# A change to a kernel

A Trainium2 kernel in raw Bass. Each change is traced through the code before it is run; then its result is given, and at the end why.

## The inputs

From the reference program:

~~~python
D_MODEL = 1024
BATCH = 1
SEQ = 1024
DEPTH = 1
DEC_BATCH = 8
DEC_SEQ = 1
PAST_LEN = 1024
PAGE_SIZE = 128
DIL_GROUPS = ((128, 1), (512, 4), (2048, 16))
N_GROUPS = len(DIL_GROUPS)
HEADS_PER_GROUP = 4
ATT_HEADS = N_GROUPS * HEADS_PER_GROUP
ATT_HEAD_DIM = 64
ATT_WIDTH = ATT_HEADS * ATT_HEAD_DIM
ATT_OUT_WIDTH = HEADS_PER_GROUP * ATT_HEAD_DIM
ALIBI_EXP = 8.0
DN_HEADS = 4
DN_HEAD_DIM = 128
DN_WIDTH = DN_HEADS * DN_HEAD_DIM
DN_CONV = 4
DN_CHUNK = 64
DT_MIN = 1e-3
DT_MAX = 1e-1
D_FF = 2816
FFN_CONV = 3
DEEPNORM_ALPHA = (2 * DEPTH) ** 0.25
DEEPNORM_BETA = (8 * DEPTH) ** -0.25
LN_EPS = 1e-5
RMS_EPS = 1e-6
OFF_DN_QKV = 3 * ATT_WIDTH
OFF_DN_Z = OFF_DN_QKV + 3 * DN_WIDTH
OFF_DN_BETA = OFF_DN_Z + DN_WIDTH
OFF_DN_A = OFF_DN_BETA + DN_HEADS
OFF_GATE = OFF_DN_A + DN_HEADS
IN_WIDTH = OFF_GATE + 2 * D_MODEL
kernel_name = 'hybrid_dilated_attn_gated_deltanet_convffn_deepnorm_step'
~~~

The reference program's inputs, by name, type and shape:

~~~text
x_prompt: float32 [1, 1024, 1024]
x_sample: float32 [8, 1, 1024]
cache_kv_w128: float32 [1, 8, 128, 2, 4, 64]
cache_kv_w512: float32 [1, 8, 512, 2, 4, 64]
cache_kv_w2048: float32 [1, 8, 1024, 2, 4, 64]
state_dn_conv: float32 [1, 8, 3, 1536]
state_dn_S: float32 [1, 8, 4, 128, 128]
state_ffn_conv: float32 [1, 8, 2, 2816]
w_in: float32 [1, 1024, 6408]
w_dn_conv: float32 [1, 4, 1536]
dn_a_log: float32 [1, 4]
dn_dt_bias: float32 [1, 4]
dn_onorm_w: float32 [1, 128]
w_att_out: float32 [1, 256, 1024]
w_dn_out: float32 [1, 512, 1024]
w_o: float32 [1, 1024, 1024]
ln1_g: float32 [1, 1024]
ln1_b: float32 [1, 1024]
w_up: float32 [1, 1024, 5632]
w_ffn_conv: float32 [1, 3, 2816]
b_ffn_conv: float32 [1, 2816]
w_down: float32 [1, 2816, 1024]
ln2_g: float32 [1, 1024]
ln2_b: float32 [1, 1024]
~~~

## The kernel

This version passes the check below. Parts that the changes do not touch are left out, as marked.

~~~python
import numpy as np
import concourse.bass as bass
from concourse import mybir
from contextlib import ExitStack
F32 = mybir.dt.float32
F32R = mybir.dt.float32r
ALU = mybir.AluOpType
ACT = mybir.ActivationFunctionType
AX = mybir.AxisListType
P = 128
D_MODEL, SEQ, SAMPLES = 1024, 1024, 8
D_FF = 2816
# ... lines 13 to 15 left out
DN_H, DN_D = 4, 128
TOK = SEQ + SAMPLES
THIRDS = 3
TW = TOK // THIRDS
# ... lines 20 to 51 left out
SPOTS, SPOT = 4, TW // 4
PAIRS = KT // 2
# ... lines 54 to 61 left out
def third(j):
    return slice(j * TW, (j + 1) * TW)
def build(nc, I, O):
    ctx = ExitStack()
    with ctx:
        def sem(name):
            return ctx.enter_context(nc.semaphore(name))
        def held(stack, name, shape, dt=F32):
            return stack.enter_context(nc.sbuf_tensor(name, shape, dt))
# ... lines 71 to 80 left out
        ident = cst[:, C_ID:C_ID + P]
# ... lines 82 to 160 left out
        late = ExitStack()
        with late:
            hh = held(late, "hh", [P, THIRDS, KT, TW], F32R)
            hl = held(late, "hl", [P, THIRDS, KT, TW], F32R)
            acc = held(late, "acc", [P, KT, TOK])
            ab = held(late, "ab", [P, 2 + TOK])
            cc = held(late, "cc", [P, TOK])
            gl = held(late, "gl", [P, TOK])
# ... lines 169 to 175 stand in the diff
            dwh = held(part, "dwh", [P, KT - 1, PIECES[-1] * P], F32R)
            dwl = held(part, "dwl", [P, KT - 1, PIECES[-1] * P], F32R)
            dws = held(part, "dws", [P, KT - 3, PIECES[-1] * P])
        U = ctx.enter_context(nc.psum_tensor("U", [P, 3, 512], F32))
        B34 = ctx.enter_context(nc.psum_tensor("B34", [P, 2, 512], F32))
        B56 = ctx.enter_context(nc.psum_tensor("B56", [P, 2, 512], F32))
# ... lines 182 to 202 left out
        small_step = sem("small_step")
        sample_rows = sem("sample_rows")
        samp_in, samp_pe, samp_act, samp_dve = sem("samp_in"), sem("samp_pe"), sem("samp_act"), sem("samp_dve")
        dcst_in, dn_in, z_in, att_in = sem("dcst_in"), sem("dn_in"), sem("z_in"), sem("att_in")
        used = sem("used")
        gates_in = [sem("gates_in0"), sem("gates_in1")]
        merged, m_high, m_low, acc_in = sem("merged"), sem("m_high"), sem("m_low"), sem("acc_in")
        ln_sq, ln_sum, ln_stat, ln_var, ln_root, ln_mean, ln_wide, ln_cent, ln_aff, h_high, h_low, ln_step = (
            sem(n) for n in ("ln_sq", "ln_sum", "ln_stat", "ln_var", "ln_root", "ln_mean", "ln_wide", "ln_cent", "ln_aff",
                             "h_high", "h_low", "ln_step"))
        fstate_in, f_zero, a_taken, f_step, f_gelu, f_prod, f_high, f_low = (
            sem(n) for n in ("fstate_in", "f_zero", "a_taken", "f_step", "f_gelu", "f_prod", "f_high", "f_low"))
        y_stored, ftail_stored = sem("y_stored"), sem("ftail_stored")
        last_in = [sem(f"last_in{n}") for n in range(3)]
        ds_in, ds_pe, ds_act, ds_dve, ds_scaled, ds_prod, ds_new, ds_o = (
            sem(n) for n in ("ds_in", "ds_pe", "ds_act", "ds_dve", "ds_scaled", "ds_prod", "ds_new", "ds_o"))
        half_set = sem("half_set")
# ... lines 220 to 256 left out
        class Steps:
            def __init__(self, eng, s):
                self.eng, self.s, self.base, self.n = eng, s, 0, 0
            def item(self, index, per):
                self.base, self.n, self.per = index * per, 0, per
            def link(self, ins):
                self.n += 1
                ins.then_inc(self.s, 1)
                self.eng.wait_ge(self.s, self.base + self.n)
# ... lines 266 to 321 left out
        def tiles():
            u = U_GATE + EARLY
            for i, n in enumerate(BESIDE_TILE):
# ... lines 325 to 341 left out
            return tuple(h[:, f // 2 - 1].rearrange("p k t -> p (k t)")[:, c] for h in (hh, hl))
        def last_slices():
            for j in range(THIRDS):
# ... lines 345 to 350 stand in the diff
            for n in LAST_SUMS.get(s, (s - 1,)):
                SUMMED[n] = s
        def two(q):
            return slice(2 * q, 2 * q + 2)
        def ffn_tiles(eng, f0, n):
            if f0 == 0:
                yield from peeled(0, 2)
                yield from pairs(eng, 2, n - 2)
            else:
# ... lines 360 to 365 stand in the diff
            for n in PIECES:
                yield n, f0, u0, before
                f0, u0, before = f0 + n, u0 + 2 * n + KT, before + 3 * KT
        block = ctx.enter_context(nc.Block())
        @block.sync
        def _(sp):
# ... lines 372 to 454 left out
            def decays(t):
                sp.dma_start(ET[:].rearrange("p h q -> p (h q)"), g_scr[t:t + 1, :].to_broadcast([P, DN_H * P])).then_inc(
# ... lines 457 to 510 left out
            def x_of(f, n):
                sp.dma_start(acc[:, bass.ds(f, n), :], I["xT"][:, bass.ds(f, n), :]).then_inc(acc_in, 16)
# ... lines 513 to 543 left out
            for j in range(THIRDS):
                for q in range(PAIRS):
                    sp.wait_ge(ln_aff, (THIRDS + j) * PAIRS + q + 1)
                    sp.dma_start(O["y"][:, two(q), third(j)], acc[:, two(q), third(j)]).then_inc(y_stored, 16)
            sp.wait_ge(y_stored, 16 * THIRDS * PAIRS)
# ... lines 549 to 551 left out
        def _(pool):
            def low(u, par):
                pool.wait_ge(w_hi, u + 1)
                nc.gpsimd.tensor_tensor(wl[:, par, :], stage[:, par, :], wh[:, par, :].bitcast(F32),
                                        ALU.subtract).then_inc(w_lo, 1)
# ... lines 557 to 587 left out
            def root(ln, j):
                pool.wait_ge(ln_var, ln * THIRDS + j + 1)
                nc.gpsimd.tensor_tensor(lst[0:SPOT, j, 8:12], lst[0:SPOT, j, 4:8], mhalf[0:SPOT, 0:SPOTS], ALU.pow).then_inc(
                    ln_root, 1)
            def h_lows(j, q):
                pool.wait_ge(h_high, j * PAIRS + q + 1)
                nc.gpsimd.tensor_tensor(hl[:, j, two(q), :], acc[:, two(q), third(j)], hh[:, j, two(q), :].bitcast(F32),
                                        ALU.subtract).then_inc(h_low, 1)
# ... lines 596 to 598 left out
            for f in range(2, KT):
                a, b = mix_weights(f)
                pool.wait_ge(w_hi, U_MIX + f + 1)
                nc.gpsimd.tensor_tensor(b, stage[:, f % 2, :], a.bitcast(F32), ALU.subtract).then_inc(w_lo, 1)
            root(0, 0)
            root(0, 1)
            low(U_FFN, 0)
            low(U_FFN + 1, 1)
            for q in range(PAIRS):
# ... lines 608 to 610 left out
            root(0, 2)
# ... lines 612 to 614 left out
            for u, par, _ in pairs(pool, U_FFN + 3, U_LAST - U_FFN - 2):
                low(u, 1 - par)
            for u in range(U_LAST + 1, UNITS):
                n = u - U_LAST - 1
                pool.wait_ge(w_hi, u + 1)
                src = stage[:, u % 2, 0:PIECES[-1] * P] if n < 2 else dws[:, n - 2, :]
                nc.gpsimd.tensor_tensor(dwl[:, n, :], src, dwh[:, n, :].bitcast(F32), ALU.subtract).then_inc(w_lo, 1)
            for j in range(THIRDS):
                root(1, j)
        @block.tensor
        def _(pe):
            def products(dst, par, j, ks, x=None, first=True, last=True):
                hi, lo = x or (xh, xl)
                for n, (k, xk) in enumerate(ks):
                    w = slice(k * P, (k + 1) * P)
                    for m, (a, b) in enumerate(((wh, hi), (wl, hi), (wh, lo))):
                        col = b[:, j, xk, :] if hi is hh else b[:, xk, third(j)]
# ... lines 632 to 643 left out
            ba_bank = (B34[0:16, 0, 0:TW], B34[0:16, 1, 0:TW], B56[0:16, 0, 0:TW])
            pe.wait_ge(wba_split, 2)
            for k in range(KT):
# ... lines 647 to 649 left out
                for j in range(THIRDS):
                    nc.tensor.matmul(ba_bank[j], wbr[:, k, :], xh[:, k, third(j)], start=first, stop=False)
                for j in range(THIRDS):
                    nc.tensor.matmul(U[:, j, 0:TW], wh[:, 0, w], xh[:, k, third(j)], start=first, stop=False)
                pe.wait_ge(w_lo, 1)
                for j in range(THIRDS):
                    nc.tensor.matmul(U[:, j, 0:TW], wl[:, 0, w], xh[:, k, third(j)], start=False, stop=False)
                pe.wait_ge(x_lo, k + 1)
                for j in range(THIRDS):
                    ins = nc.tensor.matmul(ba_bank[j], wbr[:, k, :], xl[:, k, third(j)], start=False, stop=last)
                if last:
                    ins.then_inc(ba_rows, 1)
                for j in range(THIRDS):
                    ins = nc.tensor.matmul(U[:, j, 0:TW], wh[:, 0, w], xl[:, k, third(j)], start=False, stop=last)
# ... lines 664 to 679 left out
            for b, par, g, n, prev, kind in blocks_of(pe):
# ... lines 681 to 696 left out
                for j in range(2):
                    ins = nc.tensor.transpose(B7[:, j * P:(j + 1) * P], v_st[:, j, :], ident)
# ... lines 699 to 703 left out
                for slot in range(HPG):
                    for part in range(parts):
                        c = ((slot % 2) * 2 + part) * P
                        ins = nc.tensor.transpose(B56[:, slot // 2, c:c + P], pb[:, slot, part, :], ident)
# ... lines 708 to 720 left out
            def quarter(u, par, j, c):
                if c == 0:
                    pe.wait_ge(taken, u * 3 + (j - 2))
                for m in range(4 * c, 4 * c + 4):
                    a, x = ((wh, xh), (wl, xh), (wh, xl))[m % 3]
                    k = m // 3
                    ins = nc.tensor.matmul(U[:, j, 0:TW], a[:, par, k * P:(k + 1) * P], x[:, k, third(j)],
# ... lines 728 to 824 left out
            for i, u, units in tiles():
# ... lines 826 to 866 left out
                for lv in range(LEVELS):
# ... lines 868 to 877 left out
                    elif lv == LEVELS - 2:
                        for h, n, r, c in quarter_blocks((0, 2)):
                            ins = nc.tensor.matmul(B56[QUARTER[n + 1], 1, c], Lo32[r, h, :], X[r, h, :], start=True,
                                                   stop=True)
                    else:
                        pe.wait_ge(xt_diag, i * 2 + 1)
                        for h in range(DN_H):
                            ins = nc.tensor.matmul(B56[HI, 1, h * HB:(h + 1) * HB], Loff[LO, h, :], Xw[LO, h, :],
# ... lines 886 to 891 left out
                    if lv == 5:
# ... lines 893 to 895 left out
                        for n in range(2):
                            ins = nc.tensor.transpose(B34[:, 0, n * P:(n + 1) * P], ao[:].rearrange(
                                "p h e -> p (h e)")[:, n * P:(n + 1) * P], ident)
# ... lines 899 to 905 left out
                    if lv < LEVELS - 2:
                        for h, n, r, c in quarter_blocks():
                            ins = nc.tensor.matmul(B56[r, 0, c], XTq[r, h, :], Y[r, h, :], start=True, stop=True)
# ... lines 909 to 911 left out
                    elif lv == LEVELS - 2:
                        for h, n, r, c in quarter_blocks((1,)):
                            ins = nc.tensor.matmul(B56[r, 0, c], XTq[r, h, :], Y[r, h, :], start=True, stop=True)
# ... lines 915 to 935 left out
            nc.tensor.matmul(B34[:, 1, 64:128], s64[0:64, 1, 0:1].to_broadcast([64, P]), ident[0:64, 0:64], start=True,
# ... lines 937 to 947 left out
            for n in range(8):
                h, b0 = n // 2, n % 2 * 4
                pe.wait_ge(ds_scaled, n + 1)
                bank = B56[:, n % 2, :]
                nc.tensor.matmul(bank, dcst[:, D_ONE:D_ONE + P], sdv[:, n % 2].rearrange("p i k -> p (i k)"),
                                 start=True, stop=False)
                for i in range(4):
                    col = h * SAMPLES + b0 + i
                    ins = nc.tensor.matmul(bank[:, i * P:(i + 1) * P], s64[:, 4, col:col + 1].to_broadcast([P, P]),
# ... lines 957 to 967 left out
            nc.tensor.matmul(B34[:, 1, 64:96], s64[0:32, 1, 1:2].to_broadcast([32, P]), ident[0:32, 0:32], start=True,
                             stop=True).then_inc(ds_pe, 1)
            beside.rest()
            dbank = (B34[:, 0, :], B34[:, 1, :], B56[:, 0, :])
# ... lines 972 to 980 left out
                    products(dbank[j][:, 0:TW], par, j, [(k, k) for k in range(2, 6)], (oh, ol)).then_inc(slice_done, 1)
            for f in range(2):
                branch(f, f, f == 0)
# ... lines 984 to 990 stand in the diff
                    for w in range(SPOTS):
                        a, c = j * TW + w * SPOT, 8 * j + n * SPOTS + w
# ... lines 993 to 1008 stand in the diff
                pe.wait_ge(w_lo, u + 1)
                products(U[:, j, 0:TW], par, j, ks, parts).then_inc(slice_done, 1)
            def last_later(u, n, before, last, count, read=None):
# ... lines 1012 to 1021 left out
            def mix_products(f, j, s, ks, first=True, last=True):
                a, b = mix_weights(f)
                for k in ks:
                    c = slice(k * P, (k + 1) * P)
                    for m, (w, x) in enumerate(((a, xh), (b, xh), (a, xl))):
                        ins = nc.tensor.matmul(U[:, s % 3, 0:TW], w[:, c], x[:, k, third(j)],
                                               start=first and k == ks[0] and m == 0, stop=last and k == ks[-1] and m == 2)
                return ins
            for f, j, s in mix_slices():
# ... lines 1031 to 1041 left out
                beside = {15: (ln_stats, 0), 16: (ln_stats, 1), 17: (ln_spread, 0), 18: (ln_spread, 1)}.get(s)
# ... lines 1043 to 1053 left out
            def first_tile():
                pe.wait_ge(w_lo, U_FFN + 1)
                for j in range(THIRDS):
# ... lines 1057 to 1060 left out
                    for q in range(PAIRS):
                        pe.wait_ge(h_low, j * PAIRS + q + 1)
                        ffn_slice(OPEN_A[j], 0, j, slice(2 * q, 2 * q + 2), q == 0, q == PAIRS - 1)
# ... lines 1064 to 1120 left out
        def _(act):
# ... lines 1122 to 1124 left out
            act.dma_start(bac[:], I["bac"].to_broadcast([P, 2, DN_H])).then_inc(consts_in, 16)
            def high(u, par):
                act.wait_ge(w_in[par], (u - par) * 8 + 16)
                after(act, slice_done, u * 3 - 3)
                nc.scalar.activation(wh[:, par, :], stage[:, par, :], ACT.Copy).then_inc(w_hi, 1)
            def take(u, j, dst):
                act.wait_ge(slice_done, u * 3 + (j + 1))
                nc.scalar.activation(dst, U[:, j, 0:TW], ACT.Copy).then_inc(taken, 1)
            act.wait_ge(wba_in, 16)
            nc.scalar.activation(wbr[:, :, 0:8], wba[:], ACT.Copy).then_inc(wba_split, 1)
            high(0, 0)
            for k in range(KT):
                act.wait_ge(x_in[k // 2], 16)
                nc.scalar.activation(xh[:, k, :], xraw[:, k, :], ACT.Copy).then_inc(x_hi, 1)
# ... lines 1139 to 1146 left out
            nc.scalar.activation(babuf[:, 2], babuf[:, 0], ACT.Tanh, scale=0.5).then_inc(ba_act, 1)
            nc.scalar.activation(babuf[:, 4], babuf[:, 3], ACT.Exp, scale=-1.0).then_inc(ba_act, 1)
# ... lines 1149 to 1152 left out
            for b, par, g, n, prev, kind in blocks_of(act):
# ... lines 1154 to 1166 left out
                nc.scalar.activation(vtok[:, par, :], B7[:, 0:256], ACT.Copy).then_inc(v_taken, 1)
# ... lines 1168 to 1183 left out
                nc.scalar.activation(dst, src, ACT.Copy).then_inc(pt_taken, 1)
# ... lines 1185 to 1188 left out
                if kind == "dn":
                    act.wait_ge(conv_step, f * CONV_STEPS + CONV_STEPS)
                    nc.scalar.activation(thb[:, 0:SEQ], cb[:, 0:SEQ], ACT.Tanh, scale=0.5).then_inc(conv_tanh, 1)
                elif kind == "z":
                    act.wait_ge(taken, u * 3 + 3)
                    nc.scalar.activation(thb[:], pre[:, par, 3:3 + TOK], ACT.Tanh, scale=0.5).then_inc(conv_tanh, 1)
                    if isinstance(b, int) and b == 2 * BLOCKS + 4:
                        act.wait_ge(conv_step, 12 * CONV_STEPS + SAMPLE_STEPS)
                        nc.scalar.activation(sacc[:, 1], sacc[:, 0], ACT.Tanh, scale=0.5).then_inc(sample_rows, 1)
            def start_unit(u, par):
                high(u + 1, 1 - par)
            def quarter(u, par, j, c):
                if c == 5:
# ... lines 1202 to 1204 left out
                    nc.scalar.activation(gth[:, par, third(j)], U[:, j, 0:TW], ACT.Tanh, scale=0.5).then_inc(taken, 1)
# ... lines 1206 to 1212 left out
            nc.scalar.activation(flat[:, 2048:2304], B7[0:SAMPLES, 0:256], ACT.Copy).then_inc(samp_act, 1)
            act.wait_ge(samp_act, 1)
            nc.scalar.activation(sq[:, :, 0, :], sq[:, :, 0, :], ACT.Copy, scale=HD ** -0.5).then_inc(samp_act, 1)
# ... lines 1216 to 1218 left out
            nc.scalar.activation(qb[:, 2, :], B34[:, 1, 0:256], ACT.Copy).then_inc(samp_act, 1)
# ... lines 1220 to 1229 left out
            nc.scalar.activation(oh[:, 0:2, SEQ:TOK], osp, ACT.Copy).then_inc(ao_high, 1)
# ... lines 1231 to 1236 left out
            nc.scalar.activation(onh[:], cst[:, C_ON:C_ON + 1], ACT.Copy, scale=0.5).then_inc(cf_act, 1)
            nc.scalar.activation(gT[:], B56[0:DN_H * TILES, 0, 0:P], ACT.Copy).then_inc(g_turned, 1)
# ... lines 1239 to 1245 left out
            def decayed_out(t):
                act.wait_ge(ks_done, t + 1)
                after(act, of_low, t)
                for h in range(DN_H):
                    ins = nc.scalar.activation(of[:, h, :], B34[:, 1, h * P:(h + 1) * P], ACT.Identity, bias=0.0,
                                               scale=cf[:, 1, t * DN_H + h:t * DN_H + h + 1])
                ins.then_inc(qs_taken, 1)
            def update_of(t):
                act.wait_ge(u_done, t + 1)
                nc.scalar.activation(us[:], B34[:, 0, :], ACT.Copy, scale=-1.0).then_inc(u_taken, 1)
# ... lines 1256 to 1258 left out
            def out_high(t):
                act.wait_ge(of_ready, t + 1)
                nc.scalar.activation(oh[:, 2:6, t * P:(t + 1) * P], of[:], ACT.Copy).then_inc(of_high, 1)
# ... lines 1262 to 1264 left out
            for i, u, units in tiles():
                beside = Beside(u, u % 2, units, quarter, start_unit)
                f_turn, f_keys, f_mask, f_x, f_level, f_scan = FILLS[units]
                if i < TILES:
                    act.wait_ge(front_done, i * 4 + 1)
                    nc.scalar.activation(sqk[:].rearrange("p h k -> p (h k)"), B7[:, :], ACT.Square, scale=0.5).then_inc(
# ... lines 1271 to 1284 left out
                nc.scalar.activation(sqq[:].rearrange("p h k -> p (h k)"), B56[:, 0, :], ACT.Square, scale=0.5).then_inc(
# ... lines 1286 to 1291 left out
                nc.scalar.activation(X[:], four(B56[:, 0, 0:4 * QB]), ACT.Copy).then_inc(x_taken, 1)
                beside.run(f_x)
                for lv in range(LEVELS):
                    act.wait_ge(y_done, i * LEVELS + (lv + 1))
                    if lv < LEVELS - 1:
                        nc.scalar.activation(Y[:], four(B56[:, 1, 0:4 * QB]), ACT.Copy).then_inc(y_taken, 1)
                    else:
                        nc.scalar.activation(Yw[HI], four(B56[HI, 1, 0:4 * HB]), ACT.Copy).then_inc(y_taken, 1)
                    if lv == LEVELS - 2:
# ... lines 1301 to 1303 left out
                        for n in range(2):
                            nc.scalar.activation(Xw[QUARTER[n], :, n * QB:(n + 1) * QB], X[QUARTER[n]], ACT.Copy)
                        for n in (2, 3):
                            ins = nc.scalar.activation(XTf[QUARTER[n], :, n * QB:(n + 1) * QB], XTq[QUARTER[n]], ACT.Copy)
                        ins.then_inc(xt_diag, 1)
                        for n in (0, 1):
                            ins = nc.scalar.activation(XTf[QUARTER[n], :, n * QB:(n + 1) * QB], XTq[QUARTER[n]], ACT.Copy)
# ... lines 1311 to 1324 left out
                nc.scalar.activation(oh[:, 0:2, i * P:(i + 1) * P], B34[:, 0, 0:256].rearrange(
                    "p (n k) -> p n k", n=2), ACT.Copy).then_inc(ao_high, 1)
# ... lines 1327 to 1333 left out
            nc.scalar.activation(s64[:, 0, :], sin[:, 0:8, :].rearrange("p h b -> p (h b)"), ACT.Square,
                                 scale=0.5).then_inc(ds_act, 1)
# ... lines 1336 to 1340 left out
            nc.scalar.activation(oh[:, 2:6, SEQ:TOK], sof[:], ACT.Copy).then_inc(of_high, 1)
            def merge_high(f):
                for j in range(THIRDS):
                    act.wait_ge(merged, f * 3 + (j + 1))
                    nc.scalar.activation(xh[:, bass.ds(f, 1), third(j)].squeeze(1), cc[:, third(j)], ACT.Copy,
                                         scale=0.5).then_inc(m_high, 1)
            for f, par, _ in pairs(act, 0, KT):
                high(f + (U_BRANCH + 1), 1 - par)
                merge_high(f)
            def square(f, j, s, count):
                act.wait_ge(used, count)
                dst = power[:, third(j)] if f == 0 else ab[:, s % 3 * TW:(s % 3 + 1) * TW]
                nc.scalar.activation(dst, acc[:, f, third(j)], ACT.Square).then_inc(ln_sq, 1)
            def affine(ln, j, q):
                act.wait_ge(ln_cent, (ln * THIRDS + j) * PAIRS + q + 1)
                for f in (2 * q, 2 * q + 1):
                    g, b = (C_G1, C_B1) if ln == 0 else (C_G2, C_B2)
                    ins = nc.scalar.activation(acc[:, f, third(j)], acc[:, f, third(j)], ACT.Identity,
                                               bias=cst[:, b + f:b + f + 1], scale=cst[:, g + f:g + f + 1])
                ins.then_inc(ln_aff, 1)
                if ln == 0:
                    act.wait_ge(ln_aff, j * PAIRS + q + 1)
                    act.wait_ge(slice_done, MIX_SLICE + 2 * KT + 4 + 2 * j)
                    nc.scalar.activation(hh[:, j, two(q), :], acc[:, two(q), third(j)], ACT.Copy).then_inc(h_high, 1)
            def mix_high(f):
                act.wait_ge(w_in[f % 2], (U_MIX + f - f % 2) * 8 + 16)
                nc.scalar.activation(mix_weights(f)[0], stage[:, f % 2, :], ACT.Copy).then_inc(w_hi, 1)
            def ffn_high(n):
                act.wait_ge(w_in[n], U_FFN * 8 + 16)
                act.wait_ge(slice_done, MIX_SLICE + 2 * KT + n + 1)
                nc.scalar.activation(wh[:, n, :], stage[:, n, :], ACT.Copy).then_inc(w_hi, 1)
# ... lines 1372 to 1374 left out
            for f, j, s in mix_slices():
# ... lines 1376 to 1380 left out
                for pair in MIX_AFFINE.get(s, ()):
                    affine(0, *pair)
            affine(0, 1, 3)
            def open_copy(j):
                act.wait_ge(slice_done, U_FFN * 3 + 2 * j + 1)
                nc.scalar.activation(ab[:, 2 + j * TW:2 + (j + 1) * TW], OPEN_A[j], ACT.Copy).then_inc(a_taken, 1)
            open_copy(0)
            for q in range(PAIRS - 1):
                affine(0, 2, q)
            open_copy(1)
            affine(0, 2, PAIRS - 1)
            open_copy(2)
            for n, f0, u0, before in pieces():
                for p, par, i in ffn_tiles(act, f0, n):
# ... lines 1395 to 1398 left out
                    for j in range(0 if opening(f0, p) else THIRDS):
                        act.wait_ge(slice_done, u * 3 + (j + 1))
                        nc.scalar.activation(ab[:, 2 + j * TW:2 + (j + 1) * TW], U[:, j, 0:TW], ACT.Copy).then_inc(
# ... lines 1402 to 1407 left out
                    for j in range(THIRDS):
                        act.wait_ge(f_prod, F * 3 + (THIRDS + j + 1))
                        nc.scalar.activation(xh[:, bass.ds(p, 1), third(j)].squeeze(1), cc[:, third(j)],
                                             ACT.Copy).then_inc(f_high, 1)
# ... lines 1412 to 1416 left out
            for u in range(U_LAST + 1, UNITS):
# ... lines 1418 to 1422 left out
                src = stage[:, u % 2, 0:PIECES[-1] * P] if n < 2 else dws[:, n - 2, :]
                nc.scalar.activation(dwh[:, n, :], src, ACT.Copy).then_inc(w_hi, 1)
            act.wait_ge(f_low, FT)
# ... lines 1426 to 1432 stand in the diff
                affine(1, 2, q)
        @block.vector
        def _(dve):
            nc.vector.memset(pre[:, 0, 0:3], 0.0).then_inc(zeroed, 1)
            nc.vector.memset(pre[:, 1, 0:3], 0.0).then_inc(conv_out, 1)
# ... lines 1438 to 1440 left out
            nc.vector.tensor_tensor(wbr[:, :, 8:16], wba[:], wbr[:, :, 0:8].bitcast(F32), ALU.subtract).then_inc(
                wba_split, 1)
            for k in range(KT):
                dve.wait_ge(x_hi, k + 1)
                nc.vector.tensor_tensor(xl[:, k, :], xraw[:, k, :], xh[:, k, :].bitcast(F32),
                                        ALU.subtract).then_inc(x_lo, 1)
            dve.wait_ge(ba_rows, 1)
            for j in range(THIRDS):
                src = (B34[0:16, 0, 0:TW], B34[0:16, 1, 0:TW], B56[0:16, 0, 0:TW])[j]
                ins = nc.vector.tensor_copy(cb[0:16, third(j)], src)
# ... lines 1451 to 1461 left out
            st.link(nc.vector.tensor_tensor(babuf[:, 1], babuf[:, 1], bac[:, 1, :].unsqueeze(1).to_broadcast(
# ... lines 1463 to 1472 left out
            st.link(nc.vector.scalar_tensor_tensor(babuf[:, 1], babuf[:, 1], -1.0, bac[:, 0, :].unsqueeze(1)
                                                   .to_broadcast([P, 9, DN_H]), ALU.mult, ALU.mult))
# ... lines 1475 to 1479 left out
            def sample_conv():
                tap = lambda i: cst[:, C_DNW:C_FFW].rearrange("p (f i) -> p f i", i=4)[:, :, i].unsqueeze(2).to_broadcast(
# ... lines 1482 to 1487 left out
            for b, par, g, n, prev, kind in blocks_of(dve):
# ... lines 1489 to 1493 left out
                for dst, tile, scale in ((q_st[:], 0, HD ** -0.5), (k_st[:, par], 2, 1.0)):
                    ins = nc.vector.tensor_scalar(packed(dst, g), cols(qkv[:, t + tile:t + tile + 2, 0:SEQ], g, n),
                                                  scale, None, ALU.mult)
# ... lines 1497 to 1595 left out
            nc.vector.tensor_tensor(ol[:, 0:2, SEQ:TOK], B34[:, 1, 0:2 * SAMPLES].rearrange("p (n b) -> p n b", n=2),
                                    oh[:, 0:2, SEQ:TOK].bitcast(F32), ALU.subtract).then_inc(ao_low, 1)
# ... lines 1598 to 1600 left out
            nc.vector.tensor_tensor(cf[:, 3, 0:32], B7[:, 32:64], cf[:, 0, 0:32], ALU.subtract).then_inc(cf_dve, 1)
# ... lines 1602 to 1656 left out
            def residual(t):
# ... lines 1658 to 1660 left out
                nc.vector.tensor_tensor(heads4(us[:]), heads4(us[:]), vp[:, t % 2], ALU.subtract).then_inc(r_ready, 1)
# ... lines 1662 to 1681 left out
            def out_low(t):
                dve.wait_ge(of_high, t + 1)
                nc.vector.tensor_tensor(ol[:, 2:6, t * P:(t + 1) * P], of[:], oh[:, 2:6, t * P:(t + 1) * P].bitcast(F32),
                                        ALU.subtract).then_inc(of_low, 1)
            decay_rows(0)
            for i, _, _ in tiles():
# ... lines 1688 to 1705 left out
                for lv in range(LEVELS):
# ... lines 1707 to 1709 left out
                    if lv < LEVELS - 1:
                        dve.wait_ge(z_done, i * (LEVELS - 1) + (lv + 1))
                        if lv < LEVELS - 2:
                            nc.vector.tensor_tensor(X[:], X[:], four(B56[:, 0, 0:4 * QB]), ALU.add).then_inc(x_added, 1)
                        else:
                            r = QUARTER[1]
                            nc.vector.tensor_copy(Xw[r, :, 0:QB], four(B56[r, 0, 0:4 * QB])).then_inc(x_added, 1)
# ... lines 1717 to 1728 left out
                    if lv == 0:
# ... lines 1730 to 1735 left out
                        nc.vector.tensor_tensor(amx[:, 1:4, :], abuf[:, :, :, 65], amx[:, 0, :].unsqueeze(1)
                                                .to_broadcast([P, 3, 4]), ALU.subtract).then_inc(ae_ready, 1)
# ... lines 1738 to 1740 left out
                    if lv == 2:
                        dve.wait_ge(ae_exp, i + 1)
                        w3 = amx[:, 1:4, :].unsqueeze(3).to_broadcast([P, 3, 4, 65])
# ... lines 1744 to 1748 left out
                    if lv == 3:
# ... lines 1750 to 1754 left out
                        nc.vector.tensor_tensor(ao[:], abuf[:, 0, :, 0:64], amx[:, 4, :].unsqueeze(2).to_broadcast(
# ... lines 1756 to 1761 left out
                nc.vector.tensor_tensor(ol[:, 0:2, i * P:(i + 1) * P], B34[:, 0, 0:256].rearrange(
                    "p (n k) -> p n k", n=2), oh[:, 0:2, i * P:(i + 1) * P].bitcast(F32), ALU.subtract).then_inc(ao_low, 1)
# ... lines 1764 to 1766 left out
            by_b = lambda ap: ap.unsqueeze(1).to_broadcast([SAMPLES, SAMPLES, DN_H])
            eye8 = ident[0:SAMPLES, 0:SAMPLES].unsqueeze(2).to_broadcast([SAMPLES, SAMPLES, DN_H])
# ... lines 1769 to 1783 left out
            across = lambda ap: ap.unsqueeze(2).to_broadcast([P, 4, P])
# ... lines 1785 to 1788 left out
            def decayed(n):
# ... lines 1790 to 1792 left out
                nc.vector.tensor_tensor(sdv[:, n % 2], same(ident), by(5, 0), ALU.mult).then_inc(ds_scaled, 1)
            decayed(0)
            for n in range(8):
# ... lines 1796 to 1799 left out
                st.link(nc.vector.tensor_tensor(sdv[:, n % 2], heads4(B56[:, n % 2, :]), by(4, 32), ALU.mult))
# ... lines 1801 to 1812 left out
            nc.vector.tensor_tensor(ol[:, 2:6, SEQ:TOK], sof[:], oh[:, 2:6, SEQ:TOK].bitcast(F32),
                                    ALU.subtract).then_inc(of_low, 1)
            dbank = (B34[:, 0, :], B34[:, 1, :], B56[:, 0, :])
            dve.wait_ge(state_stored, 16 * (1 + DN_H))
            dve.wait_ge(of_low, TILES + 1)
            for f, par, i in pairs(dve, 0, KT):
                dve.wait_ge(gates_in[par], (f - par) * 8 + 16)
                after(dve, m_low, f * 3)
                for j in range(THIRDS):
                    dve.wait_ge(slice_done, (f + U_BRANCH) * 3 + (j + 1))
                    nc.vector.scalar_tensor_tensor(cc[:, third(j)], gates[:, par, 0, third(j)], 1.0,
                                                   U[:, j, 0:TW], ALU.add, ALU.mult)
                    dve.wait_ge(merged, f * 3 + j)
                    nc.vector.scalar_tensor_tensor(mt, gates[:, par, 1, third(j)], 1.0,
                                                   dbank[j][:, 0:TW], ALU.add, ALU.mult).then_inc(used, 1)
                    dve.wait_ge(used, f * 3 + (j + 1))
                    nc.vector.tensor_tensor(cc[:, third(j)], cc[:, third(j)], mt, ALU.add).then_inc(merged, 1)
                for j in range(THIRDS):
                    dve.wait_ge(m_high, f * 3 + (j + 1))
                    x = (slice(None), bass.ds(f, 1), third(j))
# ... lines 1833 to 1839 stand in the diff
                dve.wait_ge(used, count)
                a, t, p = acc[:, f, third(j)], total[:, third(j)], power[:, third(j)]
                ls.link(nc.vector.tensor_tensor(t, acc[:, 0, third(j)] if f == 1 else t, a, ALU.add))
                dve.wait_ge(ln_sq, squares)
                ins = nc.vector.tensor_tensor(p, p, ab[:, s % 3 * TW:(s % 3 + 1) * TW], ALU.add)
                if f == KT - 1:
                    ins.then_inc(ln_sum, 1)
                else:
# ... lines 1848 to 1867 stand in the diff
                if s in (15, 16):
                    ln_moments(0, s - 15)
# ... lines 1870 to 1884 stand in the diff
            dve.wait_ge(fstate_in, 16)
            dve.wait_ge(f_zero, 1)
            for n, f0, u0, before in pieces():
                for p, par, i in ffn_tiles(dve, f0, n):
# ... lines 1889 to 1907 left out
                    for j in range(THIRDS):
                        dve.wait_ge(slice_done, u * 3 + (2 * j + 2 if opening(f0, p) else 3 + j + 1))
                        g = OPEN_B[j] if opening(f0, p) else U[:, j, 0:TW]
                        nc.vector.tensor_tensor(cc[:, third(j)], gl[:, third(j)], g, ALU.mult).then_inc(f_prod, 1)
                    dve.wait_ge(f_high, F * 3 + 3)
                    x = (slice(None), bass.ds(p, 1), slice(None))
                    nc.vector.tensor_tensor(xl[x].squeeze(1), cc[:], xh[x].squeeze(1).bitcast(F32),
                                            ALU.subtract).then_inc(f_low, 1)
                if f0 + n == FT:
                    break
                for f, par, i in pairs(dve, 0, KT):
                    for j in range(THIRDS):
                        dve.wait_ge(slice_done, (f + (u0 + 2 * n)) * 3 + (j + 1))
                        a = acc[:, bass.ds(f, 1), third(j)].squeeze(1)
                        nc.vector.scalar_tensor_tensor(a, a, ALPHA if f0 == 0 else 1.0, U[:, j, 0:TW], ALU.mult,
                                                       ALU.add).then_inc(used, 1)
                dve.wait_ge(used, before + 3 * KT)
            for j, f, s in last_slices():
                dve.wait_ge(slice_done, 3 * U_LAST + s + 1)
# ... lines 1927 to 1934 stand in the diff
                for pair in LAST_PAIRS.get(s, ()):
# ... lines 1936 to 1944 stand in the diff
    out = {}
    xs = np.concatenate([g("x_prompt")[0], g("x_sample")[:, 0]], 0)
    out["xT"] = np.ascontiguousarray(xs.T.reshape(KT, P, TOK).transpose(1, 0, 2))
# ... lines 1948 to 1963 left out
    for i in range(KT):
        put(win, 0, KT, OFF_GATE + i * P)
        put(win, 0, KT, OFF_GATE + D_MODEL + i * P)
# ... lines 1967 to 1991 left out
    cst[:, C_INV] = 1.0 / D_MODEL
# ... lines 1993 to 2000 left out
    for grp, (win_, d) in enumerate(DIL):
# ... lines 2002 to 2011 left out
    for grp, name in enumerate(("cache_kv_w128", "cache_kv_w512", "cache_kv_w2048")):
# ... lines 2013 to 2038 left out
def gather(r):
    y = r["y"].transpose(2, 1, 0).reshape(TOK, D_MODEL)
# ... lines 2041 to 2059 left out
    ins = {name[3:]: nc.dram_tensor(name, a.shape, mybir.dt.from_np(a.dtype), kind="ExternalInput").ap()
           for name, a in arrays.items()}
# ... lines 2062 to 2066 left out
~~~

## The check

Each version is built for the chip and then run in the instruction-level simulator with its race detector on. The run must end, and the outputs must be finite and agree with the reference within bounds. A version can fail by a data race, a semaphore race, a deadlock, NaN or inf, wrong values, a read of memory that it has not written, or a refusal by the build. The simulator fills memory that was never written with NaN and refuses most reads of bytes that still belong to an earlier tile. The race detector takes semaphore waits and drains, with what follows from them, as order. Queue order serves between TensorE's matmuls and transposes, except in the row-tile case below; on another engine it does not order a compute instruction's write after an earlier compute instruction's read, whatever the distance. It also counts as data races, when nothing orders them, two engines on one PSUM bank and 32-partition quadrant, reads included; two matmuls from different row tiles of one tiling mode into one bank and quadrant; and two Pool instructions in which different Q7 cores both read or both write the same 16 partitions, the cores being counted from each operand's start partition. A wait on an engine's compute instruction covers its earlier compute instructions. Most reads of SBUF or PSUM bytes last written under another tensor's name are refused, padding included.

## Change 1, to the kernel above

~~~diff
--- before.py
+++ after.py
@@ -169,7 +169,8 @@
             fstate = held(late, "fstate", [P, FT, SAMPLES, 2])
             ftails = held(late, "ftails", [P, FT, 10])
             fs_pad = held(late, "fs_pad", [P, 1])
-            lst = held(late, "lst", [P, THIRDS, 16])
+            lst = held(late, "lst", [P, THIRDS, 12])
+            inv = held(late, "inv", [P, P])
             mt = ab[:, 0:TW]
             total, power = cc, gl
         with ExitStack() as part:
@@ -345,6 +346,8 @@
                 for f in range(KT):
                     yield j, f, j * KT + f
         LAST_PAIRS = {13: ((0, 0),), 14: ((0, 1),), 16: ((0, 2), (0, 3)), 19: ((1, 0),), 20: ((1, 1),), 21: ((1, 2),)}
+        LAST_AFFINE = {14: ((0, 0),), 15: ((0, 1),), 17: ((0, 2), (0, 3)), 20: ((1, 0),), 21: ((1, 1),), 22: ((1, 2),)}
+        LN_CENTRED = (PAIRS, THIRDS * PAIRS + PAIRS)
         LAST_SUMS = {5: (0, 1), 6: (2, 3), 7: (4, 5), 8: (6, 7), 15: (14, 15), 16: (), 22: (21, 22), 23: (23,)}
         SUMMED = {}
         for s in range(5, 3 * KT):
@@ -360,6 +363,7 @@
                 yield from pairs(eng, 0, n)
         def opening(f0, p):
             return f0 == 0 and isinstance(p, int) and p == 0
+        LN_BANKS = ((B34[:, 0, :], B34[:, 1, :]), (B56[:, 0, :], B56[:, 1, :]), (B34[:, 0, :], B34[:, 1, :]))
         OPEN_A, OPEN_B = (U[:, 0, 0:TW], U[:, 2, 0:TW], U[:, 0, 0:TW]), (U[:, 1, 0:TW], B7[:, 0:TW], U[:, 2, 0:TW])
         def pieces():
             f0, u0, before = 0, U_FFN, 3 * (U_FFN - U_BRANCH)
@@ -984,7 +988,7 @@
             for f, par, _ in pairs(pe, 2, KT - 2):
                 branch(f, par, False)
             pe.wait_ge(m_low, 3 * KT - 3)
-            spread = ((B34[:, 0, :], B34[:, 1, :]), (B56[:, 0, :], B56[:, 1, :]), (B34[:, 0, :], B34[:, 1, :]))
+            spread = LN_BANKS
             def ln_stats(ln, j):
                 pe.wait_ge(ln_sum, ln * THIRDS + j + 1)
                 for n, src in enumerate((total, power)):
@@ -993,16 +997,15 @@
                         ins = nc.tensor.matmul(B7[0:SPOT, c:c + 1], src[:, a:a + SPOT], cst[:, C_INV:C_INV + 1],
                                                start=True, stop=True)
                 ins.then_inc(ln_stat, 1)
+                if j == 2:
+                    pe.wait_ge(ln_cent, LN_CENTRED[ln])
+                nc.tensor.matmul(spread[j][0][:, 0:TW], inv[:], total[:, third(j)], start=True, stop=True).then_inc(ln_mean, 1)
             def ln_spread(ln, j):
-                if j == 2:
-                    pe.wait_ge(ln_cent, ln * THIRDS * PAIRS + PAIRS)
-                for n, ready in enumerate((ln_root, ln_mean)):
-                    pe.wait_ge(ready, ln * THIRDS + j + 1)
-                    for w in range(SPOTS):
-                        c = 8 + n * SPOTS + w
-                        ins = nc.tensor.matmul(spread[j][n][:, w * SPOT:(w + 1) * SPOT],
-                                               lst[0:SPOT, j, c:c + 1].to_broadcast([SPOT, P]), ident[0:SPOT, 0:SPOT],
-                                               start=True, stop=True)
+                pe.wait_ge(ln_root, ln * THIRDS + j + 1)
+                for w in range(SPOTS):
+                    ins = nc.tensor.matmul(spread[j][1][:, w * SPOT:(w + 1) * SPOT],
+                                           lst[0:SPOT, j, 8 + w:9 + w].to_broadcast([SPOT, P]), ident[0:SPOT, 0:SPOT],
+                                           start=True, stop=True)
                 ins.then_inc(ln_wide, 1)
             def from_used(u, par, j, n, parts, ks):
                 pe.wait_ge(used, n)
@@ -1426,7 +1429,7 @@
             for j, f, s in last_slices():
                 n = s if f < 4 else max(s, SUMMED[s - 3] + 1)
                 square(f, j, s, LAST_USED - 3 * KT + n + 1)
-                for pair in LAST_PAIRS.get(s - 1, ()):
+                for pair in LAST_AFFINE.get(s, ()):
                     affine(1, *pair)
             affine(1, 1, PAIRS - 1)
             for q in range(PAIRS):
@@ -1833,7 +1836,7 @@
                     nc.vector.scalar_tensor_tensor(xl[x].squeeze(1), cc[:, third(j)], 0.5, xh[x].squeeze(1).bitcast(F32),
                                                    ALU.mult, ALU.subtract).then_inc(m_low, 1)
             ls = Steps(dve, ln_step)
-            spread = ((B34[:, 0, :], B34[:, 1, :]), (B56[:, 0, :], B56[:, 1, :]), (B34[:, 0, :], B34[:, 1, :]))
+            spread = LN_BANKS
             def ln_sums(f, j, s, count, squares):
                 if f == 0:
                     return
@@ -1848,20 +1851,24 @@
                     ls.link(ins)
             def ln_moments(ln, j):
                 dve.wait_ge(ln_stat, ln * THIRDS + j + 1)
-                mean, var, scratch = lst[0:SPOT, j, 0:4], lst[0:SPOT, j, 4:8], lst[0:SPOT, j, 12:16]
+                mean, var, scratch = lst[0:SPOT, j, 0:4], lst[0:SPOT, j, 4:8], lst[0:SPOT, j, 8:12]
                 ls.link(nc.vector.tensor_copy(lst[0:SPOT, j, 0:8], B7[0:SPOT, 8 * j:8 * j + 8]))
                 ls.link(nc.vector.tensor_tensor(scratch, mean, mean, ALU.mult))
                 nc.vector.scalar_tensor_tensor(var, var, LN_EPS, scratch, ALU.add, ALU.subtract).then_inc(ln_var, 1)
-            def ln_means(ln, j):
-                dve.wait_ge(ln_root, ln * THIRDS + j + 1)
-                nc.vector.tensor_tensor(lst[0:SPOT, j, 12:16], lst[0:SPOT, j, 0:4], lst[0:SPOT, j, 8:12],
-                                        ALU.mult).then_inc(ln_mean, 1)
-            def ln_centre(ln, j, q):
+            def spread_of(ln, j, n):
+                return spread[j][n][:, 0:TW].unsqueeze(1).to_broadcast([P, 2, TW])
+            def ln_shift(ln, j, q):
+                dve.wait_ge(ln_mean, ln * THIRDS + j + 1)
+                a = acc[:, two(q), third(j)]
+                ls.link(nc.vector.tensor_tensor(a, a, spread_of(ln, j, 0), ALU.subtract))
+            def ln_scale(ln, j, q):
                 dve.wait_ge(ln_wide, ln * THIRDS + j + 1)
                 a = acc[:, two(q), third(j)]
-                r, m = (bank[:, 0:TW].unsqueeze(1).to_broadcast([P, 2, TW]) for bank in spread[j])
-                ls.link(nc.vector.tensor_tensor(a, a, r, ALU.mult))
-                nc.vector.tensor_tensor(a, a, m, ALU.subtract).then_inc(ln_cent, 1)
+                nc.vector.tensor_tensor(a, a, spread_of(ln, j, 1), ALU.mult).then_inc(ln_cent, 1)
+            def ln_centre(ln, j, q):
+                ln_shift(ln, j, q)
+                ln_scale(ln, j, q)
+            nc.vector.memset(inv[:], 1.0 / D_MODEL)
             dve.wait_ge(acc_in, 16 * (KT - 1))
             for f, j, s in mix_slices():
                 dve.wait_ge(slice_done, MIX_SLICE + s + 1)
@@ -1870,15 +1877,12 @@
                 a = acc[:, f, third(j)]
                 nc.vector.scalar_tensor_tensor(a, a, ALPHA, U[:, s % 3, 0:TW], ALU.mult, ALU.add).then_inc(used, 1)
                 ln_sums(f, j, s, MIX_USED + s + 1, s + 1)
-                if s in (15, 16):
-                    ln_means(0, s - 15)
                 for pair in MIX_PAIRS.get(s, ()):
                     ln_centre(0, *pair)
             ln_moments(0, 2)
             ln_centre(0, 1, 3)
             nc.vector.memset(ab[:, 0:2], 0.0).then_inc(f_zero, 1)
             nc.vector.memset(fs_pad[:], 0.0).then_inc(f_prod, THIRDS)
-            ln_means(0, 2)
             for q in range(PAIRS):
                 ln_centre(0, 2, q)
             fs = Steps(dve, f_step)
@@ -1927,8 +1931,6 @@
                 a = acc[:, f, third(j)]
                 if s in (10, 17):
                     ln_moments(1, s // 16)
-                if s in (11, 18):
-                    ln_means(1, s // 16)
                 nc.vector.tensor_tensor(a, a, U[:, s % 3, 0:TW], ALU.add).then_inc(used, 1)
                 for n in LAST_SUMS.get(s, (s - 1,) if s > 5 else ()):
                     ln_sums(n % KT, n // KT, n, LAST_USED - 3 * KT + n + 1, THIRDS * KT + n + 1)
@@ -1936,9 +1938,10 @@
                     ln_centre(1, *pair)
             ln_centre(1, 1, PAIRS - 1)
             ln_moments(1, 2)
-            ln_means(1, 2)
             for q in range(PAIRS):
-                ln_centre(1, 2, q)
+                ln_shift(1, 2, q)
+            for q in range(PAIRS):
+                ln_scale(1, 2, q)
 def layout(x):
     f = np.float32
     g = lambda n: np.asarray(x[n])
~~~

### Trace

1. Hunks in order.
   - `lst` shrinks from 16 to 12 columns; new `inv` [P, P] F32 sits at the end of `late` (net +464 bytes).
   - `LAST_AFFINE` and `LN_CENTRED` are new tables.
   - `LN_BANKS` names the B34/B56 bank pairs.
   - `ln_stats` gains the `ln_cent` wait for j == 2 and a mean matmul `inv` × `total[:, third(j)]` into `spread[j][0]`, incrementing `ln_mean`.
   - `ln_spread` loses the `ln_cent` and `ln_mean` waits and writes only `spread[j][1]`.
   - ACT uses `LAST_AFFINE.get(s)`.
   - DVE: scratch moves to columns 8:12, `ln_means` goes, `ln_shift`/`ln_scale` replace the two-step centre, `inv` gets a memset.
   - The calls to `ln_means` go; the last third runs four shifts, then four scales.

2. Arithmetic. The old form was a·r − mean·r; the new one is (a − mean)·r. TensorE computes `lhsT.T @ rhs`, so with every element of `inv` equal to 1/1024, each output partition holds sum over partitions of `total`/1024. `total` already sums the KT = 8 blocks, so this is the mean over 1024 features, broadcast to 128 partitions. TW = 1032/3 = 344 columns, one bank of 512 fp32. Both operands are F32 in SBUF, like the stats matmuls. 1/1024 is exact. The values agree up to rounding.

3. Who writes `inv` before PE reads it? `nc.vector.memset(inv[:], 1.0 / D_MODEL)` carries no increment. It stands before the mix loop on DVE. PE's `ln_stats` first does `pe.wait_ge(ln_sum, 1)`, and `ln_sum` is incremented by a later DVE add; the check says such a wait covers earlier instructions. All 512 bytes per partition are written under this name, so no stale name remains.

4. Does the memset hit bytes still used under an earlier name? `inv` is last in `late`, so no tensor of `late` shifts apart from the shrink in `lst`; `part` opens after `late` closes and starts where `late` starts. What overlays the top of `late` earlier is left out. At the memset DVE has passed the `slice_done` waits of every branch unit, the last `m_high`, and `state_stored`, so PE's branch reads, ACT's merge copies and the state stores are behind it. No printed line shows a live user of that place. The total space cannot be formed from the printed lines; the tensor sizes grow by 464 bytes.

5. Does the narrower `lst` collide? Scratch is now 8:12, the same columns that Pool's `root` writes. DVE links the square into scratch, then the variance instruction reads it and increments `ln_var`; `root` does `pool.wait_ge(ln_var, ...)` before writing 8:12. For ln = 1, DVE writes scratch again after PE read 8 + w in `ln_spread(0, j)`. DVE waited `ln_wide` ≥ j + 1 in `ln_scale(0, j, q)`, and PE before that waited `ln_root`, which also settles Pool's read of 4:8 and its write. No index reaches 12 or beyond: `8 + w:9 + w` ends at 12 for w = 3.

6. The mean bank is now written earlier, on `ln_sum` instead of `ln_root`. Take ln = 0.
   - j = 0 writes B34 bank 0 and j = 1 writes B56 bank 0. These were `dbank` banks, last read by DVE's merge, which precedes the `ln_sum` increments and whose results were waited on through `used` and `merged`.
   - j = 2 goes back to B34 bank 0. PE waits `LN_CENTRED[0]` = 4 first. The omitted `MIX_PAIRS` must supply the first seven centres, since `(1, 3)` follows the loop; the threshold equals the former 0·12 + 4.
   - ln = 1: `LN_CENTRED[1]` = 12 + 4 = 16, equal to the former 1·3·4 + 4. `LAST_PAIRS` gives (0,0), (0,1), (0,2), (0,3) as increments 13 to 16, so 16 means third 0 is done with both banks. Its j = 0 mean overwrites B34 bank 0 last read in `ln_centre(0, 2, q)`, before DVE's next `ln_sum`.

7. Does `ln_spread` miss its removed waits? For j = 2 the `ln_cent` wait has already been met on PE: `ln_spread(ln, 2)` needs `ln_root`, hence moments, hence `ln_stat` from `ln_stats(ln, 2)`, whose wait comes after that increment but on the same queue ahead of the spread. `ln_mean` guarded columns 12:16, which no longer exist. For j = 0 and 1, `ln_root` descends from DVE's `ln_var`, which follows the old readers of bank 1.

8. Can the moved wait lock? `ln_stat` is incremented before PE waits on `ln_cent`, so `ln_moments(ln, 2)` can proceed. For ln = 0 the four centres need `ln_mean` 1 and `ln_wide` 1, from PE's entries at s = 15 and 17, ahead of `ln_stats(0, 2)`, whose `ln_sum` 3 comes only at s = 23. For ln = 1, centre 16 falls at s = 16 on DVE, and `ln_sum` 6 comes after it in DVE's queue. No cycle forms. PE's call sites for ln = 1 are left out, but the order follows from these counts.

9. `total` is `cc`, and the mean matmul reads it after `ln_stat` has risen. Can DVE overwrite `cc` too early? Within one normalization, `ln_sums` touches other thirds. The feed-forward writes of `cc`, such as `cc[:, third(j)], gl..., g`, follow `ln_shift(0, 2, q)`, which waits `ln_mean` ≥ 3. That closes all three thirds. ACT may reuse `power` (`gl`), but the mean matmul does not read it.

10. `ln_shift` writes `acc` on `ln_mean`, earlier than before. ACT's `square` reads of that third are closed by `dve.wait_ge(ln_sq, squares)` in `ln_sums`, ahead of `ln_sum`. DVE's own reads of `acc` into `total` go through `ls.link`. The shift itself is linked, so `ln_scale` sees it; `ln_cent` sits on the scale, and ACT's `affine` waits for that. For the final third the four linked shifts precede the scales, and `ln_cent` still rises 21 to 24 in q order. Each DVE instruction takes one PSUM input through a broadcast, a legal form.

11. Counts. `ln_mean` is now raised by PE only, 1 to 6 in order, and waited at `ln * THIRDS + j + 1`. `LAST_AFFINE` keys are the `LAST_PAIRS` keys plus one, exactly the former `s - 1` lookup: 13→14, 14→15, 16→17, 19→20, 20→21, 21→22.

12. B7: moved columns? `8 * j + n * SPOTS + w` is unchanged, and `ln_moments(0, 0)` at s = 15 precedes the DVE `ln_sum` 2 that lets PE write B7 again. For ln = 1 the moments at s = 10 precede the sums of slice 15.

13. Weighing: the riskiest new access is the early mean matmul into B34 bank 0 for j = 2, closed by `pe.wait_ge(ln_cent, LN_CENTRED[ln])`; next is its late read of `cc`, closed by the `ln_mean` wait in `ln_shift`. What remains open is only the unseen overlay and space for `inv`. The forecast is a pass.

Verdict before the run: it passes the check (chance of passing: 88 in 100).

### Result

The version passed the check. It also gave the right result on a Trainium2 chip.

## Why change 1 passed

A near version failed with a data race:

~~~text
PsumBankConflict: PSUM bank conflict (core 0): Activation READ(B34) and the earlier DVE READ(B34) both use PSUM bank 3, partitions 0-31, and nothing orders them: the earlier instruction is DVE instruction #1566 and engine Activation is only synchronized with DVE instructions through #1562.
Prior Instruction I-16513 : DVE TensorTensor wait:S[ln_mean]>=6 out=[dt.float32@acc_set+688:[[8256, 128], [1032, 2], [1, 344]]] in=[dt.float32@acc_set+688:[[8256, 128], [1032, 2], [1, 344]], dt.float32@B34_set:[[1024, 128], [0, 2], [1, 344]]] op=AluOpType.subtract  update:S[ln_step]++1
[cut]
~~~

From that version to this one (the hunks that bear on the fault; 5 others are left out):

~~~diff
--- before.py
+++ after.py
@@ -1448,7 +1433,4 @@
                     affine(1, *pair)
             affine(1, 1, PAIRS - 1)
-            for n, ready in ((0, ln_mean), (1, ln_wide)):
-                act.wait_ge(ready, 2 * THIRDS)
-                nc.scalar.activation((total, power)[n][:, third(2)], LN_BANKS[2][n][:, 0:TW], ACT.Copy).then_inc(ln_copied, 1)
             for q in range(PAIRS):
                 affine(1, 2, q)
~~~

The easiest place to break is the tail of the second normalization. Third 2's mean lies in `B34[:, 0, :]` and its scale in `B34[:, 1, :]`, so any second engine reading there needs an order against DVE. This version has no such second reader: `for q in range(PAIRS):` keeps all four `ln_shift(1, 2, q)` and all four `ln_scale(1, 2, q)` on DVE. ACT's `affine` waits `ln_cent` and reads only `acc` and `cst`.

The near version let ACT copy `LN_BANKS[2][n][:, 0:TW]` into third 2 of `total` and `power`. For n = 0 ACT waited `ln_mean` at 2 * THIRDS = 6, the value DVE's shift also waits for. One PE increment frees both readers and nothing orders them. The message names ACT's read of B34 and the DVE subtract with `wait:S[ln_mean]>=6` on `acc_set+688`, which is third 2, q = 0. U has three banks, so bank 3 is B34's first. "Synchronized … through #1562" likely reflects `affine(1, 1, PAIRS - 1)`: three moment instructions then precede shift #1566.

The rule comes from the check and the message: reads by two engines of one bank and quadrant conflict. The Trainium skill's PSUM page agrees, reads against reads included. Against PE, `pe.wait_ge(ln_cent, LN_CENTRED[ln])`, 4 then 16, guards the bank's reuse for third 2.

The trace in hindsight. The forecast was right. Steps 6 and 10 decided it: PE reuses B34 for third 2 only after `ln_cent` 4 or 16, and ACT's `affine` waits for the scale before touching `acc`. Recounted: 464 bytes net, thresholds 4 and 16, `ln_mean` 1 to 6, centres 21 to 24 all hold. 

The trace never set ACT against DVE as two readers of one bank, the near version's fault; step 10 comes closest.

Step 4 left the overlay and the space open. Steps 6, 8 and 12 rested on the omitted `MIX_PAIRS` and `mix_slices`, for the seven centres, `ln_sum` 3 at s = 23, and `ln_sum` 2 after the s = 15 moments. The pass settles space and raises no conflict there, without showing those lines.

To carry over. When a normalization's PSUM result gains a reader on a second engine, check that a wait orders the two readers: two waits on the same producer's increment order neither against the other.
